# A change to a kernel

A Trainium2 kernel in raw Bass. Each change is traced through the code before it is run; then its result is given, and at the end why.

## The inputs

From the reference program:

~~~python
D_MODEL = 1024
BATCH = 1
SEQ = 1024
DEPTH = 1
DEC_BATCH = 8
DEC_SEQ = 4
PAST_LEN = 8192
PAGE_SIZE = 128
D_A = D_MODEL // 2
H_A = 4
DK = D_A // H_A
DV = D_A // H_A
D_B = D_MODEL - D_A
POOL_WINDOWS = (2, 4, 8, 16)
POOL_GROUP = D_B // len(POOL_WINDOWS)
POOL_HIST = max(POOL_WINDOWS) - 1
D_MIX = D_A + D_B
D_IN = 4 * D_A + D_B
CHUNK = 64
N_EXPERTS = 32
TOP_K = 4
D_FF = 1024
SWIGLU_LIMIT = 7.0
SWIGLU_ALPHA = 1.702
EPS = 1e-6
kernel_name = "hymba_hgrn2_pool_moe_adaln_step"
_drawn_inputs = setup_inputs
def setup_inputs(seed: int = 0) -> dict:
    key = jax.random.key(seed)
    ks = jax.random.split(key, 24)
    f32 = jnp.float32
    nrm = lambda k, shp, s: jax.random.normal(k, shp, f32) * s
    return {
        "x_prompt": nrm(ks[0], (BATCH, SEQ, D_MODEL), 1.0),
        "x_sample": nrm(ks[1], (DEC_BATCH, DEC_SEQ, D_MODEL), 1.0),
        "state_hgrn": nrm(ks[2], (DEPTH, DEC_BATCH, H_A, DK, DV), 0.5),
        "state_pool": nrm(ks[3], (DEPTH, DEC_BATCH, POOL_HIST, D_B), 1.0),
        "c_prompt": nrm(ks[4], (BATCH, D_MODEL), 1.0),
        "c_sample": nrm(ks[5], (DEC_BATCH, D_MODEL), 1.0),
        "w_ada": nrm(ks[6], (DEPTH, D_MODEL, 6 * D_MODEL), 0.5 * D_MODEL ** -0.5),
        "b_ada": nrm(ks[7], (DEPTH, 6 * D_MODEL), 0.02),
        "norm1": 1.0 + nrm(ks[8], (DEPTH, D_MODEL), 0.02),
        "norm2": 1.0 + nrm(ks[9], (DEPTH, D_MODEL), 0.02),
        "w_in": nrm(ks[10], (DEPTH, D_MODEL, D_IN), D_MODEL ** -0.5),
        "lower_bounds": nrm(ks[11], (DEPTH + 1, D_A), 0.5),
        "hgrn_norm": 1.0 + nrm(ks[12], (DEPTH, H_A, DV), 0.02),
        "w_pool": nrm(ks[13], (DEPTH, len(POOL_WINDOWS), POOL_GROUP, POOL_GROUP), POOL_GROUP ** -0.5),
        "pool_scale": 1.0 + nrm(ks[14], (DEPTH, D_B), 0.1),
        "w_out": nrm(ks[15], (DEPTH, D_MIX, D_MODEL), D_MIX ** -0.5),
        "w_router": nrm(ks[16], (DEPTH, D_MODEL, N_EXPERTS), D_MODEL ** -0.5),
        "b_router": nrm(ks[17], (DEPTH, N_EXPERTS), 0.01),
        "w_gu": nrm(ks[18], (DEPTH, N_EXPERTS, D_MODEL, 2 * D_FF), D_MODEL ** -0.5),
        "b_gu": nrm(ks[19], (DEPTH, N_EXPERTS, 2 * D_FF), 0.02),
        "w_down": nrm(ks[20], (DEPTH, N_EXPERTS, D_FF, D_MODEL), D_FF ** -0.5),
        "b_down": nrm(ks[21], (DEPTH, N_EXPERTS, D_MODEL), 0.02),
        "final_norm": 1.0 + nrm(ks[22], (D_MODEL,), 0.02),
    }
def setup_inputs(seed=0):
    import zlib
    import numpy as np
    out = dict(_drawn_inputs(seed))
    spreads = {}
    factors = {'norm1': 3.156,
     'norm2': 3.0,
     'hgrn_norm': 5.531,
     'b_router': 20.056,
     'b_gu': 8.0,
     'b_down': 42.403,
     'final_norm': 7.897}
    for name, (base, spread) in spreads.items():
        noise = np.random.default_rng([zlib.crc32(name.encode()), seed]).standard_normal(out[name].shape)
        drawn = base * np.exp(spread * noise) if base else spread * noise
        out[name] = __import__('jax').numpy.asarray(drawn.astype(out[name].dtype))
    for name, factor in factors.items():
        out[name] = (out[name] * factor).astype(out[name].dtype)
    return out
~~~

## The kernel

This version passes the check below. Parts that the changes do not touch are left out, as marked.

~~~python
from contextlib import ExitStack
# ... lines 2 to 7 stand in the diff
ACT = mybir.ActivationFunctionType
AX = mybir.AxisListType.X
P = 128
D = 1024
KT = D // P
H = 4
HW = H * P
# ... lines 15 to 17 left out
NTOK = 1024
NB, TS = 8, 4
NS = NB * TS
TILES = NTOK // P
NT = NTOK + NS
NC = 1 + NB
MODS = 6
SH1, SC1, G1, SH2, SC2, G2 = range(MODS)
E = 32
TOPK = 4
FF = 1024
FT = FF // P
LIMIT = 7.0
ALPHA = 1.702
EPS = 1e-6
ITEM = 256
# ... lines 34 to 40 stand in the diff
class Signals(dict):
    def __init__(self, nc, phase):
        super().__init__()
        self.nc, self.phase = nc, phase
    def __missing__(self, name):
        self[name] = self.nc.alloc_semaphore(f"{self.phase}_{name}")
        return self[name]
# ... lines 48 to 50 left out
def modulation(nc, a, scratch):
    NP = MODS * D // 512
    BUF = 3
    s = Signals(nc, "ada")
    with ExitStack() as ctx:
        def sb(name, shape, dt=F32):
            return ctx.enter_context(nc.sbuf_tensor(name, shape, dt))
        wada = [sb(f"wada{j}", [P, KT, 512]) for j in range(BUF)]
# ... lines 59 to 61 left out
        sig = sb("sig", [NC, D])
# ... lines 63 to 65 left out
        pt = ctx.enter_context(nc.psum_tensor("pt", [P, 512], F32))
# ... lines 67 to 70 left out
        def _(sp):
            sp.dma_start(c9[0:1, :], a["c_prompt"]).then_inc(s["c_in"], 16)
            sp.dma_start(c9[1:NC, :], a["c_sample"]).then_inc(s["c_in"], 16)
            with sp.Fori(0, NP // BUF) as i:
                for j in range(BUF):
                    sp.wait_ge(s[f"w_free{j}"], i + 1)
                    sp.wait_ge(s[f"mod_free{j}"], i + 1)
                    cols = bass.ds((i * BUF + j) * 512, 512)
                    sp.dma_start(wada[j][:, :, :], w_view[:, :, cols]).then_inc(s[f"w_in{j}"], 16)
                    sp.dma_start(bada[j][:, :], a["b_ada"][0:1, cols].broadcast_to([NC, 512])).then_inc(s[f"b_in{j}"], 16)
        @block.gpsimd
        def _(pool):
# ... lines 83 to 87 left out
            pool.iota(blank[:, :, 1], [[1, SLOTS // P]], base=NT * TOPK, channel_multiplier=SLOTS // P).then_inc(s["blank"], 1)
            pool.wait_ge(s["blank"], 1)
            pool.dma_start(scratch["slots"].rearrange("(p n) c -> p n c", p=P), blank[:, :, :]).then_inc(s["list_out"], 16)
            pool.wait_ge(s["list_out"], 16)
        @block.tensor
        def _(pe):
            for j in range(BUF):
                pe.sem_inc(s[f"w_free{j}"], 1)
# ... lines 96 to 120 left out
        def _(dve):
# ... lines 122 to 128 left out
            with dve.Fori(0, NP // BUF) as i:
                for j in range(BUF):
# ... lines 131 to 133 left out
                    dve.tensor_tensor(modt[j][:, :], pm[j][0:NC, :], bada[j][:, :], ALU.add).then_inc(s[f"mod{j}"], 1)
                    dve.engine_nop().then_inc(s[f"mod_free{j}"], 1)
    s.clear()
def mixing(nc, a, scratch, out, keep):
    s = Signals(nc, "mix")
    with ExitStack() as ctx:
        def sb(name, shape, dt=F32):
            return ctx.enter_context(nc.sbuf_tensor(name, shape, dt))
# ... lines 142 to 151 left out
        cols = sb("cols", [P, 3 * H])
# ... lines 153 to 182 left out
        mixT = sb("mixT", [P, KT * P])
        ss = sb("ss", [P, 8])
        rs = sb("rs", [P, 8])
        lg = sb("lg", [P, E])
        top = sb("top", [P, 8])
        topi = sb("topi", [P, 8], U32)
        topf = sb("topf", [P, 8])
        sm = sb("sm", [P, 16])
        hot = sb("hot", [P, TOPK * E])
        hotp = sb("hotp", [P, TOPK * E])
        chosen = sb("chosen", [P, E])
        pos = sb("pos", [P, E])
        slotf = sb("slotf", [P, TOPK])
        slotc = sb("slotc", [P, TOPK], I32)
# ... lines 197 to 203 stand in the diff
        ramp = sb("ramp", [P, P], I32)
        junk = mixT
        pA, pB, pQ, pF, pV, pI, pG, pW = (ctx.enter_context(nc.psum_tensor(n, [P, 512], F32))
                                          for n in ("pA", "pB", "pQ", "pF", "pV", "pI", "pG", "pW"))
        flat_in = w_in[:, :, :].rearrange("p k n -> p (k n)")
        NBH = NB * H
        S0 = flat_in[:, 0:NBH * P].rearrange("p (b h v) -> p b h v", b=NB, h=H)
# ... lines 211 to 219 left out
        mod = scratch["mod"]
        adds = ((mul1, SC1), (add1, SH1), (gate1, G1), (mul2, SC2), (add2, SH2))
        @block.sync
        def _(sp):
            sp.dma_start(small[0:2 * H, :], a["lower_bounds"].rearrange("r (h p) -> (r h) p", p=P)).then_inc(s["small_in"], 16)
            sp.dma_start(small[2 * H:3 * H, :], a["pool_scale"].rearrange("o (h p) -> (o h) p", p=P)).then_inc(s["small_in"], 16)
            sp.dma_start(x[:, :], a["norm1"].broadcast_to([P, D])).then_inc(s["rows_in"], 16)
            sp.dma_start(h[:, :], a["norm2"].broadcast_to([P, D])).then_inc(s["rows_in"], 16)
            for dst, m in adds:
                sp.dma_start(dst[:, :], mod[0:1, m * D:(m + 1) * D].broadcast_to([P, D])).then_inc(s["rows_in"], 16)
            sp.dma_start(hnorm[:, :], a["hgrn_norm"].rearrange("o h p -> o (h p)").broadcast_to([P, HW])).then_inc(s["rows_in"], 16)
            sp.dma_start(b_rt[:, :], a["b_router"].broadcast_to([P, E])).then_inc(s["rows_in"], 16)
# ... lines 232 to 237 left out
            with sp.Fori(0, TILES) as t:
                sp.wait_ge(s["x_free"], t + 1)
                sp.dma_start(x[:, :], a["x_prompt"][0, bass.ds(t * P, P), :]).then_inc(s["x_in"], 16)
                sp.wait_ge(s["x1"], t + 1)
                sp.dma_start(scratch["x1"][bass.ds(t * P, P), :], x[:, :]).then_inc(s["x1_out"], 16)
                sp.wait_ge(s["h2"], t + 1)
                sp.dma_start(scratch["h2"][bass.ds(t * P, P), :], h[:, :]).then_inc(s["h2_out"], 16)
# ... lines 245 to 248 left out
            sp.dma_start(x[0:NS, :], a["norm1"].broadcast_to([NS, D])).then_inc(s["rows_s"], 16)
            sp.dma_start(h[0:NS, :], a["norm2"].broadcast_to([NS, D])).then_inc(s["rows_s"], 16)
            for dst, m in adds:
                for j in range(NB):
                    sp.dma_start(dst[j * TS:(j + 1) * TS, :], mod[1 + j:2 + j, m * D:(m + 1) * D].broadcast_to([TS, D])).then_inc(s["rows_s"], 16)
# ... lines 254 to 260 left out
            sp.dma_start(scratch["x1"][NTOK:NT, :], x[0:NS, :]).then_inc(s["x1_out"], 16)
            sp.wait_ge(s["h2"], TILES + 1)
            sp.dma_start(scratch["h2"][NTOK:NT, :], h[0:NS, :]).then_inc(s["h2_out"], 16)
            sp.wait_ge(s["S_s"], NBH)
            sp.dma_start(out["S_s"][0].rearrange("b h k v -> k b h v"), S0).then_inc(s["st_out"], 16)
            sp.wait_ge(s["items"], 1)
            sp.dma_start(scratch["table"], tab_f[:, :]).then_inc(s["tab_out"], 16)
# ... lines 268 to 271 left out
        def pe_tile(pe, t, T, G, blocks, sample):
            done = t + 1
            pe.wait_ge(s["h1"], done)
            for kt in range(KT):
                bank = (pA, pB)[kt // 4]
# ... lines 277 to 308 left out
            for i in range(len(blocks)):
# ... lines 310 to 312 left out
                xl = lev[i % 2]
# ... lines 314 to 339 left out
            else:
# ... lines 341 to 351 left out
                for j in range(NB):
                    bank = (pG, pF)[j % 2]
# ... lines 354 to 370 left out
            for kt in range(KT):
                bank = (pA, pB)[kt // 4]
# ... lines 373 to 480 left out
        def dve_tile(dve, t, T, G, blocks, sample):
# ... lines 482 to 510 left out
                dve.sem_inc(s["met"], 1)
# ... lines 512 to 544 left out
            if sample:
                for j in range(NB):
                    dve.wait_ge(s["S_s_mm"], j + 1)
                    bank = (pG, pF)[j % 2]
# ... lines 549 to 565 left out
            dve.tensor_tensor(lg[0:T, :], pI[0:T, 0:E], b_rt[0:T, :], ALU.add).then_inc(s["lg"], 1)
            dve.wait_ge(s["lg"], done)
            dve.sem_inc(s["met"], 1)
            dve.max(top[0:T, :], lg[0:T, :]).then_inc(s["top"], 1)
            dve.wait_ge(s["top"], done)
            dve.tensor_scalar(sm[0:T, 0:1], top[0:T, 0:1], -1.0, None, ALU.mult).then_inc(s["nmax"], 1)
            dve.max_index(topi[0:T, :], top[0:T, :], lg[0:T, :]).then_inc(s["topi"], 1)
# ... lines 573 to 587 left out
            dve.tensor_reduce(chosen[0:T, :], hot[0:T, :].rearrange("p (c e) -> p e c", c=TOPK), AX, ALU.add).then_inc(s["chosen"], 1)
            pd = pdense[0:T, bass.ds(t, 1), :] if not isinstance(t, int) else pdense[0:T, t:t + 1, :]
            dve.tensor_reduce(pos[0:T, :], hotp[0:T, :].rearrange("p (c e) -> p e c", c=TOPK), AX, ALU.add).then_inc(s["pd"], 1)
# ... lines 591 to 594 left out
            dve.tensor_tensor(pos[0:T, :], pV[0:T, 0:E], slot0[0:T, :], ALU.add).then_inc(s["pos"], 1)
            dve.wait_ge(s["pos"], done)
            dve.tensor_tensor(hot[0:T, :].rearrange("p (c e) -> p c e", c=TOPK), hot[0:T, :].rearrange("p (c e) -> p c e", c=TOPK),
                              pos[0:T, :].unsqueeze(1).broadcast_to([T, TOPK, E]), ALU.mult).then_inc(s["hotpos"], 1)
            dve.tensor_tensor(slot0[:, :], slot0[:, :], pV[:, E:2 * E], ALU.add).then_inc(s["rank_used"], 1)
            dve.wait_ge(s["hotpos"], done)
            dve.tensor_reduce(slotf[0:T, :], hot[0:T, :].rearrange("p (c e) -> p c e", c=TOPK), AX, ALU.add).then_inc(s["slotf"], 1)
# ... lines 602 to 607 left out
        def _(dve):
            dve.sem_inc(s["h2_out"], 16)
            dve.sem_inc(s["slotc_free"], 1)
# ... lines 611 to 616 left out
            dve.tensor_copy(cols[:, :], pA[:, 0:3 * H]).then_inc(s["cols"], 1)
            dve.wait_ge(s["cols"], 1)
            dve.tensor_tensor(lbd[:, :], cols[:, 0:H], cols[:, H:2 * H], ALU.subtract).then_inc(s["lbd"], 1)
            dve.wait_ge(s["lb"], 1)
            dve.tensor_scalar(oml[:, :], lb[:, :], -1.0, 1.0, ALU.mult, ALU.add)
            dve.wait_ge(s["rows_in"], 16 * 9)
            dve.scalar_tensor_tensor(out=mul1[:, :], in0=mul1[:, :], scalar=1.0, in1=x[:, :], op0=ALU.add, op1=ALU.mult)
            dve.scalar_tensor_tensor(out=mul2[:, :], in0=mul2[:, :], scalar=1.0, in1=h[:, :], op0=ALU.add, op1=ALU.mult).then_inc(s["x_free"], 1)
            dve.wait_ge(s["x_free"], 1)
            dve.wait_ge(s["consts"], 1)
            with dve.Fori(0, TILES) as t:
                dve_tile(dve, t, P, P, BLOCKS, False)
                dve.wait_ge(s["x1_out"], t * 16 + 16)
                dve.sem_inc(s["x_free"], 1)
            dve.wait_ge(s["rows_s"], 16 * (2 + 5 * NB))
            dve.scalar_tensor_tensor(out=mul1[0:NS, :], in0=mul1[0:NS, :], scalar=1.0, in1=x[0:NS, :], op0=ALU.add, op1=ALU.mult)
            dve.scalar_tensor_tensor(out=mul2[0:NS, :], in0=mul2[0:NS, :], scalar=1.0, in1=h[0:NS, :], op0=ALU.add, op1=ALU.mult).then_inc(s["rows_s_set"], 1)
# ... lines 634 to 640 stand in the diff
            dve.tensor_tensor(cnt[:, :], slot0[:, :], region0[:, :], ALU.subtract).then_inc(s["im0"], 1)
            dve.wait_ge(s["im0"], 1)
            dve.tensor_scalar(im["m"][:, :], cnt[:, :], 0.0, None, ALU.is_gt).then_inc(s["im0"], 1)
            step = 2
            for c in range(1, REGION // ITEM):
                dve.tensor_scalar(im["t"][:, :], cnt[:, :], float(c * ITEM), None, ALU.is_gt).then_inc(s["im0"], 1)
                step += 1
                dve.wait_ge(s["im0"], step)
                dve.tensor_tensor(im["m"][:, :], im["m"][:, :], im["t"][:, :], ALU.add).then_inc(s["im0"], 1)
                step += 1
                dve.wait_ge(s["im0"], step)
            dve.tensor_tensor_scan(im["cum"][:, :], ones[:, 0:E], im["m"][:, :], 0.0, ALU.mult, ALU.add).then_inc(s["im1"], 1)
            dve.wait_ge(s["im1"], 1)
            dve.tensor_scalar(im["le"][0:M, :], im["cum"][0:M, :], iota_p[0:M, 0:1], None, ALU.is_le).then_inc(s["im1"], 1)
            dve.wait_ge(s["im1"], 2)
            dve.tensor_reduce(ic[0:M, 0:1], im["le"][0:M, :], AX, ALU.add)
            dve.tensor_tensor(im["lem"][0:M, :], im["le"][0:M, :], im["m"][0:M, :], ALU.mult).then_inc(s["im1"], 1)
            dve.wait_ge(s["im1"], 3)
            dve.tensor_reduce(ic[0:M, 1:2], im["lem"][0:M, :], AX, ALU.add)
            dve.tensor_scalar(im["hot"][0:M, :], iota_e[0:M, :], ic[0:M, 0:1], None, ALU.is_equal).then_inc(s["im1"], 1)
            dve.wait_ge(s["im1"], 4)
            dve.tensor_tensor(ic[0:M, 2:3], iota_p[0:M, 0:1], ic[0:M, 1:2], ALU.subtract)
            dve.tensor_tensor(im["hot"][0:M, :], im["hot"][0:M, :], cnt[0:M, :], ALU.mult).then_inc(s["im1"], 1)
            dve.wait_ge(s["im1"], 5)
            dve.tensor_reduce(ic[0:M, 3:4], im["hot"][0:M, :], AX, ALU.add)
            dve.tensor_scalar(ic[0:M, 4:5], ic[0:M, 2:3], float(ITEM), None, ALU.mult).then_inc(s["im1"], 1)
            dve.wait_ge(s["im1"], 6)
            dve.tensor_tensor(ic[0:M, 5:6], ic[0:M, 3:4], ic[0:M, 4:5], ALU.subtract).then_inc(s["im1"], 1)
            dve.wait_ge(s["im1"], 7)
            dve.scalar_tensor_tensor(out=ic[0:M, 6:7], in0=ic[0:M, 0:1], scalar=float(REGION), in1=ic[0:M, 4:5], op0=ALU.mult, op1=ALU.add)
            dve.tensor_scalar(ic[0:M, 7:8], ic[0:M, 0:1], float(E), float(IDLE), ALU.is_equal, ALU.mult)
            dve.tensor_scalar(ic[0:M, 8:9], ic[0:M, 5:6], float(SIZES[0]), None, ALU.is_gt).then_inc(s["im1"], 1)
            step = 8
            for size in SIZES[1:-1]:
                dve.wait_ge(s["im1"], step)
                dve.tensor_tensor(ic[0:M, 7:8], ic[0:M, 7:8], ic[0:M, 8:9], ALU.add).then_inc(s["im1"], 1)
                dve.wait_ge(s["im1"], step + 1)
                dve.tensor_scalar(ic[0:M, 8:9], ic[0:M, 5:6], float(size), None, ALU.is_gt).then_inc(s["im1"], 1)
                step += 2
            dve.wait_ge(s["im1"], step)
# ... lines 681 to 689 stand in the diff
            pool.wait_ge(s["f"], done)
            pool.sem_inc(s["met"], 1)
            pool.tensor_scalar(k[:, 0:n], f[:, 0:n], -1.0, 1.0, ALU.mult, ALU.add).then_inc(s["k"], 1)
            pool.wait_ge(s["q"], done)
            pool.wait_ge(s["eb"], done)
            pool.tensor_tensor(qb[:, 0:n], q[:, 0:n], eb[:, 0:n], ALU.mult).then_inc(s["qb"], 1)
# ... lines 696 to 699 left out
            for i, B in enumerate(blocks):
# ... lines 701 to 708 left out
            src = vxs if sample else vx[:, :, :].unsqueeze(2)
# ... lines 710 to 713 left out
            for g, w in enumerate(WINDOWS):
# ... lines 715 to 720 left out
                pool.tensor_tensor(dst, c[:, :, :, sh:width], c[:, :, :, 0:nw], ALU.add).then_inc(s["win"], 1)
# ... lines 722 to 727 left out
            pool.tensor_tensor(pw1[:, 0:n].rearrange("p (h b t) -> p h b t", h=H, b=nb), wd[:, 0:n].rearrange("p (h b t) -> p h b t", h=H, b=nb),
                               src[:, :, :, HIST:HIST + tt], ALU.subtract).then_inc(s["pool_d"], 1)
            if not sample:
                pool.wait_ge(s["pool_d"], done)
                pool.sem_inc(s["met"], 1)
# ... lines 733 to 752 left out
            pool.sem_inc(s["met"], 1)
# ... lines 754 to 757 left out
            pool.sem_inc(s["slotc_free"], 1)
        @block.gpsimd
        def _(pool):
# ... lines 761 to 805 left out
            pool.tensor_scalar(slot0[:, :], iota_e[:, :], float(REGION), 0.0, ALU.mult, ALU.add)
            pool.tensor_scalar(region0[:, :], iota_e[:, :], float(REGION), 0.0, ALU.mult, ALU.add)
            for g, w in enumerate(WINDOWS):
                last = pool.tensor_scalar(icnt[:, g, :], wd[:, 0:P], float(w), 1.0, ALU.min, ALU.mult)
# ... lines 810 to 812 left out
            pool.sem_inc(s["carried"], 1)
            with pool.Fori(0, TILES) as t:
                pool_tile(pool, t, P, P, BLOCKS, False)
                pool.tensor_copy(vx[:, :, 0:HIST], vx[:, :, P:P + HIST]).then_inc(s["carried"], 1)
            pool_tile(pool, TILES, NS, TS, BLOCKS_S, True)
            pool.wait_ge(s["listed"], 64 * (TILES + 1))
# ... lines 819 to 1010 stand in the diff
    with ExitStack() as ctx:
        def sb(name, shape, dt=F32):
            return ctx.enter_context(nc.sbuf_tensor(name, shape, dt))
        def two(name, shape, dt=F32):
            return [sb(f"{name}{j}", shape, dt) for j in range(2)]
        s = Signals(nc, "cmb")
        probs, pdense, ident = keep["probs"], keep["pdense"], keep["ident"]
        gate2, gate2_s, fnorm = sb("gate2", [P, D]), sb("gate2_s", [NS, D]), sb("fnorm", [P, D])
        bdown = sb("bdown", [E, D])
        eps = sb("epsc", [P, 1])
        pr, pd, pT = two("pr", [P, TOPK]), two("pd", [P, E]), two("pT", [E, P])
        yk = two("yk", [P, TOPK, D])
        x1, acc, res, sq = two("x1c", [P, D]), two("acc", [P, D]), two("res", [P, D]), sb("sq", [P, D])
        ss, r = two("ssc", [P, 1]), two("rc", [P, 1])
        ppT = [ctx.enter_context(nc.psum_tensor(f"ppT{j}", [P, 512], F32)) for j in range(2)]
        pb = [[ctx.enter_context(nc.psum_tensor(f"pb{j}{c}", [P, 512], F32)) for c in range(2)] for j in range(2)]
        block = ctx.enter_context(nc.Block())
        PAIRS = TILES // 2
        def all_tiles(eng, body, T_last=NS):
# ... lines 1030 to 1036 left out
        def _(sp):
            sp.dma_start(gate2[:, :], scratch["mod"][0:1, G2 * D:].broadcast_to([P, D])).then_inc(s["rows"], 16)
            for j in range(NB):
                sp.dma_start(gate2_s[j * TS:(j + 1) * TS, :], scratch["mod"][1 + j:2 + j, G2 * D:].broadcast_to([TS, D])).then_inc(s["rows"], 16)
            sp.dma_start(fnorm[:, :], a["final_norm"].unsqueeze(0).broadcast_to([P, D])).then_inc(s["rows"], 16)
            sp.dma_start(bdown[:, :], a["b_down"][0]).then_inc(s["rows"], 16)
            def tile(i, u, T, t, sample):
                sp.wait_ge(s[f"sum{u}"], i + 1)
                rows = scratch["y"].rearrange("(t c) d -> t (c d)", c=TOPK)
                sp.dma_start(yk[u][0:T, :, :].rearrange("p c d -> p (c d)"), rows[NTOK:NT, :] if sample else rows[bass.ds(t * P, P), :]).then_inc(s[f"yk{u}"], 16)
                src = scratch["x1"][NTOK:NT, :] if sample else scratch["x1"][bass.ds(t * P, P), :]
                sp.dma_start(x1[u][0:T, :], src).then_inc(s[f"x1{u}"], 16)
            all_tiles(sp, tile)
        @block.gpsimd
        def _(pool):
            for u in range(2):
                pool.sem_inc(s[f"sum{u}"], 1)
            def tile(i, u, T, t, sample):
                g = gate2_s if sample else gate2
                pool.wait_ge(s["rows"], 16 * (NB + 3))
# ... lines 1057 to 1060 left out
                pool.tensor_tensor(acc[u][0:T, :], acc[u][0:T, :], x1[u][0:T, :], ALU.add).then_inc(s[f"sum{u}"], 1)
            all_tiles(pool, tile)
        @block.tensor
        def _(pe):
            pe.wait_ge(s["rows"], 16 * (NB + 3))
            def tile(i, u, T, t, sample):
                pe.wait_ge(s[f"picked{u}"], i + 1)
                pe.transpose(ppT[u][0:E, 0:T], pd[u][0:T, :], ident[0:T, 0:T]).then_inc(s[f"pT_ps{u}"], 1)
# ... lines 1069 to 1071 left out
                last.then_inc(s[f"bias{u}"], 1)
            all_tiles(pe, tile)
        @block.scalar
        def _(act):
            for u in range(2):
                act.sem_inc(s[f"out{u}"], 16)
            def tile(i, u, T, t, sample):
                act.wait_ge(s[f"pT_ps{u}"], i + 1)
                act.activation(pT[u][:, 0:T], ppT[u][0:E, 0:T], ACT.Copy).then_inc(s[f"pT{u}"], 1)
# ... lines 1081 to 1084 left out
                act.activation(r[u][0:T, :], ss[u][0:T, :], ACT.Ln, scale=1.0 / D, bias=eps[0:T, :]).then_inc(s[f"ln{u}"], 1)
                act.wait_ge(s[f"ln{u}"], i + 1)
                act.activation(r[u][0:T, :], r[u][0:T, :], ACT.Exp, scale=-0.5).then_inc(s[f"r{u}"], 1)
# ... lines 1088 to 1094 left out
        def _(dve):
            dve.memset(eps[:, :], EPS).then_inc(s["epsc"], 1)
            dve.wait_ge(s["rows"], 16 * (NB + 3))
            def tile(i, u, T, t, sample):
# ... lines 1099 to 1101 left out
                dve.wait_ge(s[f"bias{u}"], i + 1)
                dve.wait_ge(s[f"yk{u}"], i * 16 + 16)
                for c in range(2):
                    last = dve.scalar_tensor_tensor(out=acc[u][0:T, c * 512:(c + 1) * 512], in0=yk[u][0:T, 0, c * 512:(c + 1) * 512], scalar=pr[u][0:T, 0:1],
                                                    in1=pb[u][c][0:T, :], op0=ALU.mult, op1=ALU.add)
                last.then_inc(s[f"part{u}"], 1)
                for c in range(1, TOPK):
                    dve.wait_ge(s[f"part{u}"], i * (TOPK - 1) + c)
                    last = dve.scalar_tensor_tensor(out=acc[u][0:T, :], in0=yk[u][0:T, c, :], scalar=pr[u][0:T, c:c + 1],
                                                    in1=acc[u][0:T, :], op0=ALU.mult, op1=ALU.add)
                    last.then_inc(s[f"part{u}" if c < TOPK - 1 else f"weighed{u}"], 1)
# ... lines 1113 to 1115 left out
                                         op0=ALU.mult, op1=ALU.mult).then_inc(s[f"res{u}"], 1)
            all_tiles(dve, tile)
def build(nc, a, out):
    def dram(name, shape, dt=F32):
        return nc.dram_tensor(name, shape, dt, kind="Internal").ap()
    scratch = {
        "mod": dram("mod", (NC, MODS * D)),
# ... lines 1123 to 1129 stand in the diff
        keep = {
            "probs": ctx.enter_context(nc.sbuf_tensor("probs", [P, TILES + 1, TOPK], F32)),
            "pdense": ctx.enter_context(nc.sbuf_tensor("pdense", [P, TILES + 1, E], F32)),
            "ident": ctx.enter_context(nc.sbuf_tensor("ident", [P, P], F32)),
        }
        modulation(nc, a, scratch)
        mixing(nc, a, scratch, out, keep)
        experts(nc, a, scratch)
        combination(nc, a, scratch, out, keep)
OUTPUTS = {
    "y_p": (1, NTOK, D), "y_s": (NB, TS, D), "S_p": (1, 1, H, P, P), "H_p": (1, 1, HIST, HW),
# ... lines 1141 to 1155 left out
~~~

## The check

Each version is built for the chip and then run in the instruction-level simulator with its race detector on. The run must end, and the outputs must be finite and agree with the reference within bounds. A version can fail by a data race, a semaphore race, a deadlock, NaN or inf, wrong values, a read of memory that it has not written, or a refusal by the build. The simulator fills memory that was never written with NaN and refuses most reads of bytes that still belong to an earlier tile.

## Change 1, to the kernel above

~~~diff
--- before.py
+++ after.py
@@ -2,6 +2,7 @@
 import concourse.bass as bass
 from concourse import mybir
 F32 = mybir.dt.float32
+F32R = mybir.dt.float32r
 I32 = mybir.dt.int32
 U32 = mybir.dt.uint32
 ALU = mybir.AluOpType
@@ -34,7 +35,7 @@
 REGION = -(-NT // ITEM) * ITEM
 SLOTS = E * REGION
 ITEMS = E + NT * TOPK // ITEM
-SIZES = (128, 160, 192, 256)
+SIZES = (96, 112, 128, 144, 160, 176, 192, 256)
 IDLE = len(SIZES)
 BLOCKS = (1, 2, 4, 8, 16, 32, 64)
 BLOCKS_S = (1, 2)
@@ -197,7 +198,7 @@
         entry = sb("entry", [P, TOPK, 2], I32)
         im = {n: sb("im_" + n, [P, E]) for n in ("m", "t", "cum", "le", "lem", "hot")}
         ic = sb("ic", [P, 16])
-        tab_f = sb("tab_f", [ITEMS, 4], I32)
+        tab_f = sb("tab_f", [ITEMS + 1, 3], I32)
         region0 = sb("region0", [P, E])
         iota_pi = sb("iota_pi", [P, 1], I32)
         iota_p = sb("iota_p", [P, 1])
@@ -634,7 +635,7 @@
             dve.wait_ge(s["rows_s_set"], 1)
             dve.memset(A[0:NS, 0:H * NS], 0.0)
             dve_tile(dve, TILES, NS, TS, BLOCKS_S, True)
-            M = ITEMS
+            M = ITEMS + 1
             dve.wait_ge(s["rank_used"], TILES + 1)
             cnt = pos
             dve.wait_ge(s["slotc"], TILES + 1)
@@ -681,9 +682,8 @@
             dve.tensor_tensor(ic[0:M, 7:8], ic[0:M, 7:8], ic[0:M, 8:9], ALU.add).then_inc(s["im1"], 1)
             dve.wait_ge(s["im1"], step + 1)
             dve.tensor_copy(tab_f[:, 0:1], ic[0:M, 7:8])
-            dve.tensor_copy(tab_f[:, 1:2], ic[0:M, 0:1])
-            dve.tensor_copy(tab_f[:, 3:4], im["cum"][0:M, E - 1:E])
-            dve.tensor_copy(tab_f[:, 2:3], ic[0:M, 6:7]).then_inc(s["items"], 1)
+            dve.tensor_scalar(tab_f[:, 1:2], ic[0:M, 0:1], float(E - 1), None, ALU.min)
+            dve.tensor_scalar(tab_f[:, 2:3], ic[0:M, 6:7], float(SLOTS - ITEM), None, ALU.min).then_inc(s["items"], 1)
         def pool_tile(pool, t, T, G, blocks, sample):
             done = t + 1
             n = H * T
@@ -819,192 +819,294 @@
     s.clear()
 def experts(nc, a, scratch):
     s = Signals(nc, "moe")
+    UNITS, GU = FT + 4, FT
+    PIECES, RAW = UNITS // 2, 3
+    SPLIT, AHEAD, BANKS = 4, 3, 3
     with ExitStack() as ctx:
         def sb(name, shape, dt=F32):
             return ctx.enter_context(nc.sbuf_tensor(name, shape, dt))
         def ps(name):
             return ctx.enter_context(nc.psum_tensor(name, [P, 512], F32))
-        GP = FF // 256
-        DP = 2
-        wgu = [sb(f"wgu{j}", [P, 2, KT, 256]) for j in range(GP)]
-        wdn = [sb(f"wdn{j}", [P, FT // DP, D]) for j in range(DP)]
-        table = sb("table", [1, ITEMS * 4], I32)
+        raw = [sb(f"raw{j}", [P, 2, KT, 256]) for j in range(RAW)]
+        hi = [sb(f"hi{j}", [P, 2, KT, P], F32R) for j in range(SPLIT)]
+        lo = [sb(f"lo{j}", [P, 2, KT, P], F32R) for j in range(SPLIT)]
+        table = sb("table", [1, (ITEMS + 1) * 3], I32)
         identm = sb("identm", [P, P])
         idx = sb("idx", [P, 2, 2], I32)
+        dest = sb("dest", [P, 2], I32)
         xg = [sb(f"xg{m}", [P, D]) for m in range(2)]
-        xT = sb("xT", [P, KT, ITEM])
+        xhi, xlo = sb("xhi", [P, KT, ITEM], F32R), sb("xlo", [P, KT, ITEM], F32R)
         brow = sb("brow", [2 * FT, P])
         bcol = sb("bcol", [P, 2 * FT])
-        gate = [sb(f"gatem{j}", [P, ITEM]) for j in range(2)]
-        sig = [sb(f"sigm{j}", [P, ITEM]) for j in range(2)]
-        up = [sb(f"up{j}", [P, ITEM]) for j in range(2)]
-        glu = [sb(f"glu{j}", [P, ITEM]) for j in range(2)]
-        actT = sb("actT", [P, FT, ITEM])
+        gate, sig, up, glu, act1 = ([sb(f"{n}{j}", [P, ITEM]) for j in range(2)] for n in ("gatem", "sigm", "upm", "glum", "actm"))
+        ahi, alo = sb("ahi", [P, FT, ITEM], F32R), sb("alo", [P, FT, ITEM], F32R)
+        yT = sb("yT", [P, KT, ITEM])
         y = [sb(f"y{m}", [P, D]) for m in range(2)]
-        pt = [ps("pt0"), ps("pt1")]
-        pg = [ps("pg0"), ps("pg1")]
-        pu = [ps("pu0"), ps("pu1")]
+        px = [ps("px0"), ps("px1")]
+        pz = [ps(f"pz{j}") for j in range(BANKS)]
         py = [ps("py0"), ps("py1")]
+        pb = ps("pbias")
         block = ctx.enter_context(nc.Block())
         gu_view = a["w_gu"][0].rearrange("e (k p) (u n) -> e u p k n", p=P, u=2)
-        dn_view = a["w_down"][0].rearrange("e (k p) n -> e p k n", p=P)
+        dn_view = a["w_down"][0].rearrange("e (k p) (q n) -> e q p k n", p=P, n=256)
         bgu_view = a["b_gu"][0].rearrange("e (j p) -> e j p", p=P)
         def field(eng, i, c, top):
-            return eng.value_load(table[0:1, bass.ds(i * 4 + c, 1)], min_val=0, max_val=top)
+            return eng.value_load(table[0:1, bass.ds(i * 3 + c, 1)], min_val=0, max_val=top)
         def per_class(eng, body):
-            eng.wait_ge(s["table"], 16)
             with eng.Fori(0, ITEMS) as i:
                 cls = field(eng, i, 0, IDLE)
                 for v, n in enumerate(SIZES):
                     with eng.If(cls == v):
                         body(i, n)
+        def raw_unit(k):
+            piece = raw[k // 2 % RAW]
+            if k < GU:
+                return piece[:, :, :, k % 2 * P:(k % 2 + 1) * P]
+            return piece[:, k % 2, :, :].rearrange("p k (u n) -> p u k n", u=2)
         @block.sync
         def _(sp):
             sp.dma_start(table[:, :], scratch["table"].rearrange("i c -> (i c)").unsqueeze(0)).then_inc(s["table"], 16)
             sp.wait_ge(s["table"], 16)
+            def load(e, q):
+                for u in range(2):
+                    src = (gu_view[bass.ds(e, 1), u, :, :, q * 256:(q + 1) * 256] if q < GU // 2
+                           else dn_view[bass.ds(e, 1), 2 * q - GU + u])
+                    sp.dma_start(raw[q % RAW][:, u, :, :], src.rearrange("o p k n -> (o p) k n")).then_inc(s[f"raw{q % RAW}"], 16)
+            def load_bias(e):
+                sp.dma_start(brow[:, :], bgu_view[bass.ds(e, 1)].rearrange("o j p -> (o j) p")).then_inc(s["brow"], 16)
+            e0 = field(sp, 0, 1, E - 1)
+            load_bias(e0)
+            for q in range(RAW):
+                load(e0, q)
             with sp.Fori(0, ITEMS) as i:
                 cls = field(sp, i, 0, IDLE)
                 with sp.If(cls < IDLE):
                     e = field(sp, i, 1, E - 1)
-                    sp.wait_ge(s["bcol_ps"], i + 1)
-                    sp.dma_start(brow[:, :], bgu_view[bass.ds(e, 1)].rearrange("o j p -> (o j) p")).then_inc(s["brow"], 16)
-                    for j in range(GP):
-                        sp.wait_ge(s["up_mm"], i * FT + 2 * j + 2)
-                        for u in range(2):
-                            sp.dma_start(wgu[j][:, u, :, :], gu_view[bass.ds(e, 1), u, :, :, j * 256:(j + 1) * 256].rearrange("o p k n -> (o p) k n")).then_inc(s[f"wgu{j}"], 16)
-                    for j in range(DP):
-                        sp.wait_ge(s["y_mm1"], i * 2 + 2)
-                        sp.dma_start(wdn[j][:, :, :], dn_view[bass.ds(e, 1), :, j * FT // DP:(j + 1) * FT // DP, :].rearrange("o p k n -> (o p) k n")).then_inc(s[f"wdn{j}"], 16)
+                    e_next = field(sp, i + 1, 1, E - 1)
+                    for q in range(RAW, PIECES + RAW):
+                        sp.wait_ge(s["lo"], i * UNITS + 2 * (q - RAW) + 2)
+                        load(e if q < PIECES else e_next, q % PIECES)
+                        if q == RAW:
+                            sp.wait_ge(s["bcol_ps"], i + 1)
+                            load_bias(e_next)
         @block.gpsimd
         def _(pool):
             pool.memset(identm[:, :], 0.0).then_inc(s["ident0"], 1)
             pool.wait_ge(s["ident0"], 1)
             pool.affine_select(out=identm[:, :], in_=identm[:, :], compare_op=ALU.not_equal, fill=1.0,
                                base=0, pattern=[[-1, P]], channel_multiplier=1).then_inc(s["ident"], 1)
-            def gather(i, first):
-                pool.wait_ge(s["xT_ps1"], i * 2 + 2)
+            def gather(item):
+                first = field(pool, item, 2, SLOTS - ITEM)
                 for m in range(2):
                     pool.dma_start(idx[:, m, :], scratch["slots"][bass.ds(first + m * P, P), :]).then_inc(s["idx"], 16)
-                pool.wait_ge(s["idx"], i * 32 + 32)
+                pool.wait_ge(s["idx"], item * 32 + 32)
                 pool.sem_inc(s["met"], 1)
                 for m in range(2):
                     pool.indirect_dma_start(xg[m][:, :], None, scratch["h2"][:, :],
                                             bass.IndirectOffsetOnAxis(ap=idx[:, m, 0:1], axis=0)).then_inc(s["xg"], 16)
             def item(i, n):
-                gather(i, field(pool, i, 2, SLOTS - ITEM))
-                for j in range(FT):
-                    pool.wait_ge(s["sig"], i * FT + j + 1)
-                    pool.tensor_tensor(glu[j % 2][:, 0:n], gate[j % 2][:, 0:n], sig[j % 2][:, 0:n], ALU.mult).then_inc(s["glu"], 1)
-                for m, rows_m in enumerate((min(P, n), n - P)):
-                    if rows_m:
-                        pool.wait_ge(s["y0"], 2 * i + m + 2)
-                        pool.wait_ge(s["y1"], 2 * i + m + 2)
-                        pool.sem_inc(s["met"], 1)
-                        pool.indirect_dma_start(scratch["y"][:, :], bass.IndirectOffsetOnAxis(ap=idx[0:rows_m, m, 1:2], axis=0),
-                                                y[m][0:rows_m, :], None, bounds_check=NT * TOPK - 1, oob_is_err=False)\
-                            .then_inc(s["y_out"], 32 if n == P else 16)
+                pool.wait_ge(s["x_ps"], i * 4 + 4)
+                pool.sem_inc(s["met"], 1)
+                pool.tensor_copy(dest[:, :], idx[:, :, 1]).then_inc(s["dest"], 1)
+                pool.wait_ge(s["dest"], i + 1)
+                gather(i + 1)
+                for j in range(GU + 1):
+                    if j < GU:
+                        pool.wait_ge(s["sig"], i * GU + j + 1)
+                        pool.tensor_tensor(glu[j % 2][:, 0:n], gate[j % 2][:, 0:n], sig[j % 2][:, 0:n], ALU.mult).then_inc(s["glu"], 1)
+                    if j:
+                        c = j - 1
+                        pool.wait_ge(s["ahi"], i * GU + c + 1)
+                        pool.tensor_tensor(alo[:, c, 0:n], act1[c % 2][:, 0:n], ahi[:, c, 0:n].bitcast(F32), ALU.subtract).then_inc(s["alo"], 1)
+                pool.wait_ge(s["y0"], 2 * i + 2)
+                pool.wait_ge(s["y1"], 2 * i + 2)
+                pool.sem_inc(s["met"], 1)
+                for m, rows in enumerate((min(P, n), n - P)):
+                    if rows > 0:
+                        pool.indirect_dma_start(scratch["y"][:, :], bass.IndirectOffsetOnAxis(ap=dest[0:rows, m:m + 1], axis=0),
+                                                y[m][0:rows, :], None, bounds_check=NT * TOPK - 1, oob_is_err=False)\
+                            .then_inc(s["y_out"], 32 if n <= P else 16)
                 pool.wait_ge(s["y_out"], i * 32 + 32)
                 pool.sem_inc(s["y_free"], 1)
+            pool.wait_ge(s["table"], 16)
+            gather(0)
             pool.sem_inc(s["y_free"], 1)
+            pool.sem_inc(s["alo"], 2)
             per_class(pool, item)
         @block.tensor
         def _(pe):
-            pe.sem_inc(s["bcol_ps"], 1)
-            pe.sem_inc(s["xT_ps1"], 2)
-            pe.sem_inc(s["up_mm"], FT)
-            pe.sem_inc(s["y_mm1"], 2)
+            def transpose_rows(item, g):
+                m, half = g // 2, g % 2
+                if g == 0:
+                    pe.wait_ge(s["xg"], item * 32 + 32)
+                else:
+                    pe.wait_ge(s["xlo"], item * 4 + g - 1)
+                for c in range(4):
+                    last = pe.transpose(px[half][:, c * P:(c + 1) * P], xg[m][:, (half * 4 + c) * P:(half * 4 + c + 1) * P], identm[:, :])
+                last.then_inc(s["x_ps"], 1)
+            def transpose_bias(item):
+                pe.wait_ge(s["brow"], item * 16 + 16)
+                pe.sem_inc(s["met"], 1)
+                pe.transpose(pb[:, 0:2 * FT], brow[:, :], identm[0:2 * FT, 0:2 * FT]).then_inc(s["bcol_ps"], 1)
+            def products(bank, cols, n, k, u, xh, xl, alo=None):
+                out = bank[:, cols:cols + n]
+                for kt in range(KT):
+                    if alo is not None and kt == KT - 1:
+                        pe.wait_ge(s["alo"], alo)
+                    wh, wl = hi[k % SPLIT][:, u, kt, :], lo[k % SPLIT][:, u, kt, :]
+                    pe.matmul(out, wh, xh[:, kt, 0:n], start=(kt == 0), stop=False)
+                    pe.matmul(out, wh, xl[:, kt, 0:n], start=False, stop=False)
+                    last = pe.matmul(out, wl, xh[:, kt, 0:n], start=False, stop=(kt == KT - 1))
+                return last
+            def transpose_y(i, n, half):
+                pe.wait_ge(s["act_read"], i * UNITS + GU + 2 * half + 2 + BANKS)
+                pe.wait_ge(s["y0"], 2 * i + half) if half else None
+                pe.wait_ge(s["y1"], 2 * i + half) if half else None
+                for m, rows in enumerate((min(P, n), n - P)):
+                    if rows > 0:
+                        for c in range(4):
+                            bank, at = (py[m], c * P) if n > P else (py[c // 2], c % 2 * P)
+                            last = pe.transpose(bank[0:rows, at:at + P], yT[:, half * 4 + c, m * P:m * P + rows], identm[:, :])
+                last.then_inc(s["y_ps"], 1)
+            def item(i, n):
+                for k in range(UNITS):
+                    if k == 0:
+                        pe.wait_ge(s["xlo"], i * 4 + 4)
+                    if k == GU:
+                        transpose_rows(i + 1, 0)
+                        transpose_rows(i + 1, 1)
+                        pe.wait_ge(s["alo"], i * GU + GU + 1)
+                    pe.wait_ge(s["lo"], i * UNITS + k + 1)
+                    pe.wait_ge(s["act_read"], i * UNITS + k + 1)
+                    xh, xl = (xhi, xlo) if k < GU else (ahi, alo)
+                    for u in range(2):
+                        last = products(pz[k % BANKS], u * 256, n, k, u, xh, xl, i * GU + GU + 2 if (k, u) == (GU, 0) else None)
+                    last.then_inc(s["unit_mm"], 1)
+                    if k == GU:
+                        transpose_rows(i + 1, 2)
+                        transpose_rows(i + 1, 3)
+                    if k == GU + 1:
+                        transpose_bias(i + 1)
+                    if k == GU + 2:
+                        transpose_y(i, n, 0)
+                transpose_y(i, n, 1)
             pe.wait_ge(s["ident"], 1)
-            def item(i, n):
-                rows = [min(P, n), n - P]
-                pe.wait_ge(s["xg"], i * 32 + 32)
-                for g in range(4):
-                    m, half = g // 2, g % 2
-                    if g >= 2:
-                        pe.wait_ge(s[f"xT{half}"], 2 * i + m)
-                    for c in range(4):
-                        last = pe.transpose(pt[half][:, c * P:(c + 1) * P], xg[m][:, (half * 4 + c) * P:(half * 4 + c + 1) * P], identm[:, :])
-                    last.then_inc(s[f"xT_ps{half}"], 1)
-                pe.wait_ge(s["brow"], i * 16 + 16)
-                pe.wait_ge(s["xT0"], 2 * i + 2)
-                pe.wait_ge(s["xT1"], 2 * i + 2)
-                pe.sem_inc(s["met"], 1)
-                pe.transpose(pt[0][:, 0:2 * FT], brow[:, :], identm[0:2 * FT, 0:2 * FT]).then_inc(s["bcol_ps"], 1)
-                for j in range(FT):
-                    if j % 2 == 0:
-                        pe.wait_ge(s[f"wgu{j // 2}"], i * 32 + 32)
-                    pe.wait_ge(s["gate_up_read"], i * FT + j + 1)
-                    for u, bank in ((0, pg[j % 2]), (1, pu[j % 2])):
-                        for kt in range(KT):
-                            last = pe.matmul(bank[:, 0:n], wgu[j // 2][:, u, kt, (j % 2) * P:(j % 2 + 1) * P], xT[:, kt, 0:n],
-                                             start=(kt == 0), stop=(kt == KT - 1))
-                        last.then_inc(s[("gate_mm", "up_mm")[u]], 1)
-                pe.wait_ge(s["act"], i * FT + FT)
-                for m, rows_m in enumerate(rows):
-                    for half in range(2):
-                        if rows_m == 0:
-                            continue
-                        pe.wait_ge(s[f"y{half}"], 2 * i + m + 1)
-                        for ft in range(FT):
-                            if m == 0 and half == 0 and ft % (FT // DP) == 0:
-                                pe.wait_ge(s[f"wdn{ft // (FT // DP)}"], i * 16 + 16)
-                            last = pe.matmul(py[half][0:rows_m, :], actT[:, ft, m * P:m * P + rows_m],
-                                             wdn[ft // (FT // DP)][:, ft % (FT // DP), half * 512:(half + 1) * 512],
-                                             start=(ft == 0), stop=(ft == FT - 1))
-                        last.then_inc(s[f"y_mm{half}"], 2 if n == P else 1)
+            pe.wait_ge(s["table"], 16)
+            pe.sem_inc(s["unit_mm"], 1)
+            for g in range(4):
+                transpose_rows(0, g)
+            transpose_bias(0)
             per_class(pe, item)
+        def unit_halves(bank, n):
+            return bank[:, :].rearrange("p (u n) -> p u n", u=2)[:, :, 0:n]
         @block.scalar
         def _(act):
+            def split_hi(i, k):
+                kk = k % UNITS
+                q = kk // 2
+                act.wait_ge(s[f"raw{q % RAW}"], (i + k // UNITS) * 64 + q // RAW * 32 + 32)
+                if k >= AHEAD:
+                    act.wait_ge(s["unit_mm"], i * UNITS + k - AHEAD + 1)
+                act.activation(hi[kk % SPLIT][:, :, :, :], raw_unit(kk), ACT.Copy).then_inc(s["hi"], 1)
+            def rows_hi(item, g):
+                m, half = g // 2, g % 2
+                act.wait_ge(s["x_ps"], item * 4 + g + 1)
+                act.activation(xhi[:, half * 4:half * 4 + 4, m * P:(m + 1) * P], px[half][:, :].rearrange("p (k t) -> p k t", k=4), ACT.Copy).then_inc(s["xhi"], 1)
+            def act_hi(i, n, j):
+                act.wait_ge(s["act"], i * GU + j + 1)
+                act.activation(ahi[:, j, 0:n], act1[j % 2][:, 0:n], ACT.Copy).then_inc(s["ahi"], 1)
+            def y_out(i, n, half):
+                act.wait_ge(s["y_ps"], 2 * i + half + 1)
+                if half == 0:
+                    act.wait_ge(s["y_free"], i + 1)
+                w = 512 if n > P else 256
+                act.activation(y[0][0:min(P, n), half * 512:half * 512 + w], py[0][0:min(P, n), 0:w], ACT.Copy).then_inc(s["y0"], 1)
             def item(i, n):
-                for m in range(2):
-                    act.wait_ge(s["xT_ps0"], 2 * i + m + 1)
-                    act.activation(xT[:, 0:4, m * P:(m + 1) * P], pt[0][:, :].rearrange("p (k t) -> p k t", k=4), ACT.Copy).then_inc(s["xT0"], 1)
-                for j in range(FT):
-                    act.wait_ge(s["gate"], i * FT + j + 1)
-                    act.activation(sig[j % 2][:, 0:n], gate[j % 2][:, 0:n], ACT.Sigmoid, scale=ALPHA).then_inc(s["sig"], 1)
-                    act.wait_ge(s["up_mm"], i * FT + FT + j + 1)
-                    act.activation(up[j % 2][:, 0:n], pu[j % 2][:, 0:n], ACT.Identity, bias=bcol[:, FT + j:FT + j + 1]).then_inc(s["up"], 1)
-                act.wait_ge(s["y_free"], i + 1)
-                for m, rows_m in enumerate((min(P, n), n - P)):
-                    if rows_m == 0:
-                        continue
-                    whole = 2 if n == P else 1
-                    act.wait_ge(s["y_mm0"], 2 * i + m + 1)
-                    act.activation(y[m][0:rows_m, 0:512], py[0][0:rows_m, :], ACT.Copy).then_inc(s["y0"], whole)
-            act.sem_inc(s["y0"], 1)
+                for k in range(UNITS):
+                    split_hi(i, k + AHEAD)
+                    if 1 <= k <= GU:
+                        act_hi(i, n, k - 1)
+                    if k == GU:
+                        rows_hi(i + 1, 0)
+                        rows_hi(i + 1, 1)
+                    act.wait_ge(s["unit_mm"], i * UNITS + k + 2)
+                    if k < GU:
+                        act.wait_ge(s["dve_read"], i * GU + k + 1)
+                        act.activation(sig[k % 2][:, 0:n], gate[k % 2][:, 0:n], ACT.Sigmoid, scale=ALPHA).then_inc(s["sig"], 1)
+                        act.activation(up[k % 2][:, 0:n], pz[k % BANKS][:, 256:256 + n], ACT.Identity, bias=bcol[:, FT + k:FT + k + 1]).then_inc(s["act_read"], 1)
+                    else:
+                        act.activation(yT[:, 2 * (k - GU):2 * (k - GU) + 2, 0:n], unit_halves(pz[k % BANKS], n), ACT.Copy).then_inc(s["act_read"], 1)
+                    if k == GU + 1:
+                        rows_hi(i + 1, 2)
+                        rows_hi(i + 1, 3)
+                    if k == UNITS - 1:
+                        y_out(i, n, 0)
+                y_out(i, n, 1)
+            act.sem_inc(s["act_read"], BANKS)
+            act.wait_ge(s["table"], 16)
+            for g in range(4):
+                rows_hi(0, g)
+            for k in range(AHEAD):
+                split_hi(0, k)
+            act.wait_ge(s["bcol"], 1)
             per_class(act, item)
         @block.vector
         def _(dve):
-            dve.sem_inc(s["gate_up_read"], 2)
-            dve.sem_inc(s["y1"], 1)
+            def split_lo(i, k):
+                kk = k % UNITS
+                dve.wait_ge(s["hi"], i * UNITS + k + 1)
+                dve.tensor_tensor(lo[kk % SPLIT][:, :, :, :], raw_unit(kk), hi[kk % SPLIT][:, :, :, :].bitcast(F32), ALU.subtract).then_inc(s["lo"], 1)
+            def rows_lo(item, g):
+                m, half = g // 2, g % 2
+                dve.wait_ge(s["xhi"], item * 4 + g + 1)
+                at = (slice(None), slice(half * 4, half * 4 + 4), slice(m * P, (m + 1) * P))
+                dve.tensor_tensor(xlo[at], px[half][:, :].rearrange("p (k t) -> p k t", k=4), xhi[at].bitcast(F32), ALU.subtract).then_inc(s["xlo"], 1)
+            def bias_cols(item):
+                dve.wait_ge(s["bcol_ps"], item + 1)
+                dve.tensor_copy(bcol[:, :], pb[:, 0:2 * FT]).then_inc(s["bcol"], 1)
+                dve.wait_ge(s["bcol"], item + 1)
+            def finish(i, n, j):
+                dve.wait_ge(s["act_read"], i * UNITS + j + 1 + BANKS)
+                dve.tensor_scalar(up[j % 2][:, 0:n], up[j % 2][:, 0:n], -LIMIT, LIMIT, ALU.max, ALU.min).then_inc(s["clip"], 1)
+                dve.wait_ge(s["clip"], i * GU + j + 1)
+                dve.wait_ge(s["glu"], i * GU + j + 1)
+                dve.wait_ge(s["alo"], i * GU + j + 1)
+                dve.scalar_tensor_tensor(out=act1[j % 2][:, 0:n], in0=up[j % 2][:, 0:n], scalar=1.0, in1=glu[j % 2][:, 0:n],
+                                         op0=ALU.add, op1=ALU.mult).then_inc(s["act"], 1)
+            def y_out(i, n, half):
+                dve.wait_ge(s["y_ps"], 2 * i + half + 1)
+                if half == 0:
+                    dve.wait_ge(s["y_free"], i + 1)
+                if n > P:
+                    dve.tensor_copy(y[1][0:n - P, half * 512:(half + 1) * 512], py[1][0:n - P, :]).then_inc(s["y1"], 1)
+                else:
+                    dve.tensor_copy(y[0][0:n, half * 512 + 256:(half + 1) * 512], py[1][0:n, 0:256]).then_inc(s["y1"], 1)
             def item(i, n):
-                for m in range(2):
-                    dve.wait_ge(s["xT_ps1"], 2 * i + m + 3)
-                    dve.tensor_copy(xT[:, 4:8, m * P:(m + 1) * P], pt[1][:, :].rearrange("p (k t) -> p k t", k=4)).then_inc(s["xT1"], 1)
-                dve.wait_ge(s["bcol_ps"], i + 2)
-                dve.tensor_copy(bcol[:, :], pt[0][:, 0:2 * FT]).then_inc(s["bcol"], 1)
-                dve.wait_ge(s["bcol"], i + 1)
-                def finish(j):
-                    dve.wait_ge(s["up"], i * FT + j + 1)
-                    dve.tensor_scalar(up[j % 2][:, 0:n], up[j % 2][:, 0:n], -LIMIT, LIMIT, ALU.max, ALU.min).then_inc(s["clip"], 1)
-                    dve.wait_ge(s["clip"], i * FT + j + 1)
-                    dve.wait_ge(s["glu"], i * FT + j + 1)
-                    dve.scalar_tensor_tensor(out=actT[:, j, 0:n], in0=up[j % 2][:, 0:n], scalar=1.0, in1=glu[j % 2][:, 0:n],
-                                             op0=ALU.add, op1=ALU.mult).then_inc(s["act"], 1)
-                for j in range(FT):
-                    dve.wait_ge(s["gate_mm"], i * FT + j + 1)
-                    dve.tensor_scalar(gate[j % 2][:, 0:n], pg[j % 2][:, 0:n], bcol[:, j:j + 1], LIMIT, ALU.add, ALU.min).then_inc(s["gate"], 1)
-                    if j:
-                        finish(j - 1)
-                    dve.wait_ge(s["up"], i * FT + j + 1)
-                    dve.wait_ge(s["gate"], i * FT + j + 1)
-                    dve.sem_inc(s["gate_up_read"], 1)
-                finish(FT - 1)
-                for m, rows_m in enumerate((min(P, n), n - P)):
-                    if rows_m == 0:
-                        continue
-                    dve.wait_ge(s["y_mm1"], 2 * i + m + 3)
-                    dve.wait_ge(s["y_free"], i + 1)
-                    dve.tensor_copy(y[m][0:rows_m, 512:1024], py[1][0:rows_m, :]).then_inc(s["y1"], 2 if n == P else 1)
+                for k in range(UNITS):
+                    split_lo(i, k + AHEAD)
+                    if k == GU:
+                        finish(i, n, GU - 1)
+                        rows_lo(i + 1, 0)
+                        rows_lo(i + 1, 1)
+                    if k < GU:
+                        dve.wait_ge(s["unit_mm"], i * UNITS + k + 2)
+                        dve.tensor_scalar(gate[k % 2][:, 0:n], pz[k % BANKS][:, 0:n], bcol[:, k:k + 1], LIMIT, ALU.add, ALU.min).then_inc(s["dve_read"], 1)
+                    if k == GU + 1:
+                        rows_lo(i + 1, 2)
+                        rows_lo(i + 1, 3)
+                    if 1 <= k < GU:
+                        finish(i, n, k - 1)
+                    if k == GU + 2:
+                        bias_cols(i + 1)
+                    if k == UNITS - 1:
+                        y_out(i, n, 0)
+                y_out(i, n, 1)
+            dve.wait_ge(s["table"], 16)
+            for g in range(4):
+                rows_lo(0, g)
+            for k in range(AHEAD):
+                split_lo(0, k)
+            bias_cols(0)
             per_class(dve, item)
     s.clear()
 def combination(nc, a, scratch, out, keep):
@@ -1123,7 +1225,7 @@
         "x1": dram("x1_rows", (NT, D)),
         "h2": dram("h2_rows", (NT, D)),
         "slots": dram("slots", (SLOTS, 2), I32),
-        "table": dram("item_table", (ITEMS, 4), I32),
+        "table": dram("item_table", (ITEMS + 1, 3), I32),
         "y": dram("expert_rows", (NT * TOPK, D)),
     }
     with ExitStack() as ctx:
~~~

### Trace

1. The hunks, in order.
- `F32R` is added. `SIZES` grows from 4 to 8 entries, so `IDLE` becomes 8.
- `tab_f` becomes `[ITEMS + 1, 3]`, and M becomes 49 (ITEMS = 32 + 4224 // 256 = 48).
- Table columns 1 and 2 are clamped, and column 3 goes.
- `experts` is rewritten: raw ring of 3, `hi`/`lo` rings of 4, banks `px` 2, `pz` 3, `py` 2, `pb` 1, new semaphores, one-item prefetch.
- The DRAM `table` becomes `(ITEMS + 1, 3)`.

2. Table. `step` starts at 8, six trips over `SIZES[1:-1]` take it to 20, and the last add makes `im1` 21, matching `step + 1`. For an idle row the expert is 32, `ic3` is 0 and `ic5` is at most 0, so no threshold fires and the class is exactly 8. The clamps give expert 31 and first slot 40704, and 40704 + 256 = 40960 = SLOTS. All three columns and all 49 rows are written, so `field(sp, i + 1, 1, E - 1)` at i = 47 reads row 48, which exists. Idle rows form the tail, so counts keyed on i stay contiguous.

3. Space and operands. Raw takes 49152 bytes, `hi` plus `lo` 65536, `xg` 8192, `xhi`/`xlo` 16384, the five pairs 10240, `ahi`/`alo` 16384, `yT` and `y` 16384: about 182 KB plus small tensors, under 208 KiB. Eight PSUM banks are used, each one bank wide. Pool touches only SBUF. The `F32R` operands are written under that dtype by ACT, DVE or Pool. The Trainium skill does not say that such an output is refused.

4. Raw ring. Does unit k read the right piece? Pieces 0 to 5 use buffers q % 3, each load adds 32, and each buffer gets 64 per item. `split_hi` waits `(i + k // UNITS) * 64 + q // RAW * 32 + 32`: item 0, k = 0 waits 32; k = 6 waits 64; k = 12 waits 96. A reload at q = 6 waits `lo` >= 12i + 8, which covers units 6 and 7 of piece 3, the former tenant. DVE's read follows ACT's through `hi`. Down unit 8 takes `piece[:, 0]`, block 0; unit 11 takes block 3. The layout holds.

5. Split rings. `split_hi(i, k + 3)` waits `unit_mm` >= 12i + k + 1. With one seed this means unit k - 1 finished, the former tenant of slot (k + 3) % 4. `lo` follows `hi`, so that ring closes too.

6. PSUM. Unit k waits `act_read` >= 12i + k + 1; with three seeds, unit k - 3 has been read. ACT waits `dve_read` before its `pz` read, so DVE has left the bank. Each bank holds two groups, u = 0 and u = 1, but u = 0 ends before the `start` of u = 1. The Trainium skill's PSUM page says that flag clears bits and not data, so the first half stays.
`px[0]` for g = 2 waits `xlo` >= 4·item + 1. `py` half 1 waits `y0` and `y1` >= 2i + 1; half 0 of the next item is ordered by `act_read`, which follows ACT's `y_out` and, through `dve_read`, DVE's.

7. Gate chain and deadlock. At k = 1, ACT's `act_hi(0)` waits `act`. DVE writes gate 1 after unit 1, then runs `finish(0)`, which needs `up` 0, `glu` 0 and only the seed of `alo`. PE's unit 1 needs nothing from ACT's trip 1, so there is no cycle. A middle trip k = 5 needs `alo` >= 8i + 5, really three done (0 to 2). Pool makes `alo` 2 at its j = 3, before `glu` 4.
At k = 8 PE waits `alo` >= 8i + 9 (seven real), and before kt = 7 waits 8i + 10 (eight real). Pool's j = 8 trip makes the last one from `ahi` 7, which ACT issues ahead of its unit-8 wait. The chain closes.

8. Prefetch of rows and bias. Pool copies `dest` and waits for it before `gather(i + 1)` overwrites `idx`; `y_out` >= 32i + 32 frees `dest`. `xhi` is rewritten at k = 8 after ACT saw unit 7 complete. `transpose_bias(i + 1)` writes `pb` after `bias_cols(i)`, through later `lo` values. DVE rewrites `bcol` at k = 10 after `finish(7)` saw ACT's last bias read. `rows > 0` covers n = 96 and 112, where n - P is negative.

9. Output layout. For n <= 128, chunks 0 and 1 go to `py[0]`, 2 and 3 to `py[1]`; ACT writes columns half·512 to +256 and DVE the next 256. For n > 128, each bank holds one row group's 512 columns. Both match.

10. The last active item L. SP still runs q = 6, 7, 8 with `e_next` from an idle or spare row. Is each of those loads awaited? Piece 0 is awaited by units 12 and 13, piece 1 by unit 14, since AHEAD is 3 units. Piece 2 goes to `raw[2]`; its first reader would be unit 16, `split_hi` at k = 4 of item L + 1, which never runs. SP has no wait after the loop. So two DMAs, with 32 increments of `raw2`, have no waiter. The bias and row prefetches do have waiters (`transpose_bias`, `transpose_rows`).

11. Consequence. The old code waited for every expert load. Now `s.clear()` follows with `raw2` increments that nothing orders against it; the body of that method is among the omitted lines 48 to 50. The DMA page of the Trainium skill says that only the full completion count shows the data landed, and that one issuing engine does not order its DMAs.
The memory is reused as well. `keep` takes 1808 bytes, so by allocation order `raw[2]` spans about 34576 to 50960. In `combination`, `yk` starts near 19.5 KB and its two 16384-byte tiles run to about 52 KB, and SP's first `yk` load waits only for the seed of `sum0`. No printed wait puts the leftover load before that write. In elapsed time the load has four whole units and the output stage to land, so a collision on values is unlikely; the missing edge remains.

12. Weighing. The steady-state pipeline, table, banks and layout close. The remaining fault is the tail prefetch into `raw[2]`: on every schedule its increments are left outstanding at the phase's `s.clear()`, and its bytes are reused afterwards. The clear is met before the `yk` write, so a semaphore race ranks first and a data race second. A pass is possible if the end of the block covers outstanding DMAs or the check looks only at actual overlap. The forecast is a failure at the unawaited `raw2` increments.

Verdict before the run: it fails with a semaphore race (chance of passing: 42 in 100).

### Result

The version failed with a semaphore race.

~~~text
SemaphoreRace: Pool (I-11765) clears semaphore 104:moe_raw2 from 2080 to 0 but is not ordered after these increments of it, which may then land after it:
  SP (I-2033) (incremented it to 2064)
  SP (I-2038) (incremented it to 2080)
~~~

## Trying a fix

Steps 10 and 11 found this: SP's I-2033 and I-2038 carry the last 32 of `raw2`'s 2080 increments, the tail prefetch. A repair can make an engine wait for them before Pool's clear; SP knows the count in every item, 64·i + 96.

~~~diff
--- before.py
+++ after.py
@@ -890,4 +890,5 @@
                             sp.wait_ge(s["bcol_ps"], i + 1)
                             load_bias(e_next)
+                    sp.wait_ge(s[f"raw{RAW - 1}"], i * 64 + 96)
         @block.gpsimd
         def _(pool):
~~~

After item i, SP has issued 2·(i + 1) + 1 pieces into `raw[2]`, so `raw2` ends at 64·i + 96, or 2080 at i = 31. The wait counts every increment and depends only on loads already issued, so it adds no cycle, and it also orders the bytes before `combination`. ACT already awaits the prefetches on `raw0` and `raw1`. The risks are another uncleared count or wrong values that the race hid; both look small. Chance of passing: 86 in 100.

The patched version passed the check.

The run confirms that SP's wait orders `raw2` before the clear and that it closes no cycle; the patched version was not run on a chip. The patch cures the fault but adds more order than needed. SP holds back the next item's first reload until `raw[2]` has landed, in every item. Only the last active item needs the wait, so a test of class column 0 in row i + 1 could guard it.

## Why change 1 failed

The deciding rule comes from the message: a semaphore may be cleared only after every increment of it is ordered, and the end of the block does not order a DMA of SP that no engine awaited. Before the change PE waited in the same item for every `wgu` and `wdn` load. After it, no engine awaited the full count of the last load into `raw[2]`, so a late write into SBUF that the next phase reuses is possible on a chip; whether it would land that late was not run.

The trace in hindsight. One phrase is false: step 12 says that on every schedule the increments of `raw2` "are left outstanding" at `s.clear()`. The message shows the clear taking the semaphore from its full count, so in this run both had landed; what is missing is an order, not the arrival. Step 10 decided the case and holds. The result settles the doubt in step 12: the end of the block does not order these DMAs before the clear. Step 11's SBUF overlap with `yk` assumes allocation order, and the time margin in it is a guess; the message shows neither. In the patched version SP waits for those bytes too, so that possible second fault is closed with the first. Step 11 also relied on the omitted body of `clear`; the message confirms that Pool clears the semaphore.

To carry over. When a change makes a load run ahead of its consumers, compare the load's look-ahead with the consumers' look-ahead at the last real item, buffer by buffer, and look for a wait on every leftover load before the semaphores are cleared and the memory is reused.
